# A change to a kernel

A Trainium2 kernel in raw Bass. Each change is traced through the code before it is run; then its result is given, and at the end why.

## The inputs

From the reference program:

~~~python
D_MODEL = 1024
BATCH = 1
SEQ = 512
DEPTH = 1
GRID_W = 64
CTX_LEN = 256
CTX_CHUNK = 64
N_MOD = 6
EPS = 1e-6
HG_HEADS = 8
HG_HEAD_K = 128
HG_HEAD_V = D_MODEL // HG_HEADS
HG_KEY = HG_HEADS * HG_HEAD_K
HG_VAL = HG_HEADS * HG_HEAD_V
GLA_HEADS = 4
GLA_KEY = D_MODEL // 2
GLA_VAL = D_MODEL
GLA_HEAD_K = GLA_KEY // GLA_HEADS
GLA_HEAD_V = GLA_VAL // GLA_HEADS
GLA_GATE_RANK = 16
GLA_GATE_NORMALIZER = 16.0
IN_SIZES = (HG_KEY, HG_KEY, HG_KEY, HG_VAL, HG_VAL,
            GLA_KEY, GLA_KEY, GLA_VAL, GLA_VAL, GLA_GATE_RANK, GLA_GATE_RANK,
            D_MODEL, D_MODEL)
D_IN = 3 * HG_KEY + 2 * HG_VAL + 2 * GLA_KEY + 2 * GLA_VAL + 2 * GLA_GATE_RANK + 2 * D_MODEL
PEER_HEADS = 8
PEER_N_KEYS = 128
PEER_EXPERTS = PEER_N_KEYS * PEER_N_KEYS
PEER_QUERY_DIM = 256
PEER_SUB_DIM = PEER_QUERY_DIM // 2
PEER_TOPK = 16
PEER_BLOCK = 128
DEPTH_2 = 2
N_EVEN = (DEPTH_2 + 1) // 2
N_ODD = DEPTH_2 // 2
NEG = -1e30
TINY = 1e-30
Q_BLOCK = 128
D_FF = 2816
MLA_HEADS = 8
def setup_inputs(seed=0):
    out = dict(first_inputs(seed))
    for name, value in second_inputs(seed + 1).items():
        if name != "x":
            out[name + "_2"] = value
    return out
def setup_inputs(seed=0):
    import zlib
    import numpy as np
    out = dict(_drawn_inputs(seed))
    spreads = {}
    factors = {'c_ctx': 3.71,
     'ada_b': 3.109,
     'hgrn_norm_g': 3.781,
     'gla_gk_w': 2.678,
     'gla_gk_b': 8.0,
     'gla_norm_g': 4.539,
     'norm_ffn_g': 8.0,
     'peer_wq': 3.046,
     'peer_k1': 3.13,
     'peer_k2': 3.118,
     'peer_u': 3.416,
     'peer_v': 3.049,
     'mix_norm_2': 2.823,
     'mla_q_a_norm_2': 8.0,
     'mla_kv_a_norm_2': 5.181,
     'mla_q_norm_2': 8.0,
     'mla_k_norm_2': 8.0,
     'dil_q_norm_2': 8.0,
     'dil_k_norm_2': 8.0,
     'swa_q_norm_2': 8.0,
     'swa_k_norm_2': 8.0,
     'swa_sinks_2': 112.893,
     'nsa_q_norm_2': 8.0,
     'nsa_k_norm_2': 8.0,
     'nsa_cmp_pos_2': 3.631}
    for name, (base, spread) in spreads.items():
        noise = np.random.default_rng([zlib.crc32(name.encode()), seed]).standard_normal(out[name].shape)
        drawn = base * np.exp(spread * noise) if base else spread * noise
        out[name] = jnp.asarray(drawn.astype(out[name].dtype))
    for name, factor in factors.items():
        out[name] = (out[name] * factor).astype(out[name].dtype)
    return out
~~~

## The kernel

This version passes the check below. Parts that the changes do not touch are left out, as marked.

~~~python
from contextlib import ExitStack
import numpy as np
import concourse.bass as bass
from concourse import mybir
ALU = mybir.AluOpType
ACTF = mybir.ActivationFunctionType
F32 = mybir.dt.float32
BF16 = mybir.dt.bfloat16
F32R = mybir.dt.float32r
U32 = mybir.dt.uint32
AX = mybir.AxisListType.X
NEG = -1e30
# ... lines 13 to 23 left out
ARENA = 53100
COLS = {}
_at = 0
for _n, _w in (("c", 16), ("ada_b", 48), ("mix_g", 8), ("lbl", 32), ("hg_g", 1), ("gkb", 8), ("gla_g", 2),
               ("ffn_g", 8), ("fin_g", 8), ("n1", 16), ("nm", 16), ("n2", 16), ("mqa", 2), ("mkva", 1),
               ("mq", 1), ("mk", 1), ("dq", 1), ("dk", 1), ("sq", 1), ("sk", 1), ("nq", 1), ("nk", 3),
               ("pos", 64), ("sink", 8)):
# ... lines 31 to 33 left out
CST = {}
_at = 0
for _n, _w in (("ident", 128), ("bd64", 128), ("ones", 128), ("iota", 128), ("causal", 512), ("cadd", 124),
               ("cmul", 124), ("rot", 96), ("cos", 512), ("sin", 512), ("flip", 128)):
# ... lines 38 to 41 left out
TABLES = (("swa", 8, 0, LT), ("nsa", 8, 8, LT), ("d1", 4, 0, LD1), ("d4", 4, 4, LD4), ("d16", 4, 8, LD4))
# ... lines 43 to 50 left out
    def wait_ge(self, sem, n):
        if n > self.got.get(sem.name, 0):
            self.got[sem.name] = n
            self.e.wait_ge(sem, n)
# ... lines 55 to 62 left out
def build(nc, I, out, scr, y_d, g_d, h_d, stop=None):
    with ExitStack() as ctx:
        def sem(name):
            return ctx.enter_context(nc.semaphore(name))
        arena = ctx.enter_context(nc.sbuf_tensor("arena", [128, ARENA], F32))
        base = nc.sbuf_base - 4 * ARENA
        banks = [ctx.enter_context(nc.psum_tensor(f"bank{i}", [128, 512], F32))[:, :] for i in range(8)]
        top = [0]
        def alloc(n, dt=F32):
            words = n if dt == F32 else (n * {BF16: 2, U32: 4}[dt] + 3) // 4
            a = top[0]
            top[0] += words
            assert top[0] <= ARENA, top[0]
            v = arena[:, a:a + words]
            return v if dt == F32 else v.bitcast(dt)
        n_r = [0]
        def alloc_r(n):
            top[0] += -(top[0] + base // 4) % 8
            a = top[0]
            top[0] += n
            assert top[0] <= ARENA, top[0]
            n_r[0] += 1
            return nc.alloc_sbuf_tensor_at(f"r{n_r[0]}", [128, n], F32R, offset=base + 4 * a)[:, :]
        def tiles(n, w, dt=F32):
            return [alloc(w, dt) for _ in range(n)]
# ... lines 88 to 110 left out
        acc = arena[:, ARENA - S:ARENA]
        hold = top[0]
        ident, bd64, ones, iota = (cst[:, CST[n][0]:CST[n][0] + 128] for n in ("ident", "bd64", "ones", "iota"))
# ... lines 114 to 201 left out
        def dve_normed(dve, q, dst, src, r, gain, tmp, shift=None):
            w = r.shape[1]
            for t in range(KT + 1):
# ... lines 205 to 208 left out
                if t:
                    k = t - 1
                    v = tmp[k % 4][:, 0:w]
                    hi, lo = dst[k]
# ... lines 213 to 218 left out
        def act_normed(act, q, dst, tmp, w, shift=None):
            for k in range(KT):
                act.wait_ge(s_hv, 8 * SCALED[q] + k + 1)
                if shift:
                    act.e.activation(dst[k][0], tmp[k % 4][:, 0:w], ACTF.Identity, bias=shift[k]).then_inc(s_hhi, 1)
                else:
                    act.e.activation(dst[k][0], tmp[k % 4][:, 0:w], ACTF.Copy).then_inc(s_hhi, 1)
# ... lines 226 to 252 left out
        mark = top[0]
        tmp0 = tiles(4, S)
# ... lines 255 to 257 left out
        top[0] = ARENA - 4 * LD1
        tb = tiles(2, LD1)
        ohp = tiles(2, LD1)
# ... lines 261 to 320 left out
        def pe_table(pe, i):
            for j, (t, a, b) in enumerate(chunks):
                if t == i:
                    _, nh, c0, _ = TABLES[i]
                    pe.wait_ge(s_oh[i % 2], 16 * (i // 2 + 1))
                    pe.wait_ge(s_tbc, j - 1)
                    pe.e.matmul(banks[5 + j % 2][0:nh, 0:b - a], relx[0:33, c0:c0 + nh], ohp[i % 2][0:33, a:b], start=True,
# ... lines 328 to 369 left out
        def dve_first(dve):
            dve.e.memset(eps, EPS)
            dve.e.memset(one, 1.0)
            dve.e.memset(relx[32:33, :], NEG)
            dve.wait_ge(s_cst, 32)
            dve.e.tensor_tensor(comb[0:4, :], ident[0:4, 0:2], ident[0:4, 2:4], ALU.add)
            dve.e.tensor_tensor(fg1, col("fin_g", 0, 8), col("n1", 0, 8), ALU.mult)
            for j, (nm, sc) in enumerate((("mq", 96 ** -0.5), ("dq", 0.125), ("sq", 0.125), ("nq", 0.125))):
                t = dve.e.tensor_scalar(gsc[:, j:j + 1], col(nm), sc, None, ALU.mult)
            t.then_inc(s_set, 1)
            dve.wait_ge(s_sil, 2)
            dve.e.tensor_tensor(sil4[:, :, 2:4], sil3, sil4[:, :, 0:2].bitcast(F32), ALU.subtract).then_inc(s_sil, 1)
            dve_low(dve, AHEAD)
            for b in range(5):
                if b < 4:
                    dve_low(dve, 4)
                for j, (t, a, e_) in enumerate(chunks):
                    if t == b:
                        nh = TABLES[b][1]
                        dve.wait_ge(s_tbm, j + 1)
                        dve.wait_ge(s_tab, 16 * (b - 1))
                        dve.e.tensor_copy(tb[b % 2][0:nh, a:e_], banks[5 + j % 2][0:nh, 0:e_ - a]).then_inc(s_tbc, 1)
                if b < 4:
                    dve_mod_add(dve, b, banks[4])
            dve_scaled(dve, 0, 8, "mix_g", 4)
            e0, e1 = lbt[:, 32:48], lbt[:, 48:64]
            l0, l1 = col("lbl", 0, 16), col("lbl", 16, 16)
            dve.e.tensor_tensor(lb, l0, l1, ALU.max).then_inc(s_lb, 1)
            dve.wait_ge(s_lb, 1)
            dve.e.tensor_tensor(e0, l0, lb, ALU.subtract).then_inc(s_lb, 1)
            dve.e.tensor_tensor(e1, l1, lb, ALU.subtract).then_inc(s_lb, 1)
            dve.wait_ge(s_lb, 4)
            dve.e.tensor_tensor(oml, e0, e1, ALU.add).then_inc(s_lb, 1)
            dve.wait_ge(s_lb, 5)
            dve.e.reciprocal(oml, oml).then_inc(s_lb, 1)
            dve.wait_ge(s_lb, 6)
            dve.e.tensor_tensor(lb, e0, oml, ALU.mult).then_inc(s_lb, 1)
            dve.wait_ge(s_lb, 7)
            dve.e.tensor_scalar(oml, lb, -1.0, 1.0, ALU.mult, ALU.add).then_inc(s_lb, 1)
            dve.wait_ge(s_m1, 2)
            dve.wait_ge(s_frms, 2)
            dve_normed(dve, 0, hl, xT, rx, [mod1[:, k, 0:1] for k in range(KT)], tmp0, [modt[:, k, 0:1] for k in range(KT)])
            dve.wait_ge(s_frms, 4)
            dve_normed(dve, 1, hcl, xc, rc, [mod1[:, k, 1:2] for k in range(KT)], tmp0,
                       [modt[:, k, 1:2] for k in range(KT)])
        top[0] = mark
# ... lines 416 to 431 left out
        mx1, mx2 = tiles(2, S), tiles(2, S)
        mx4, mkt = tiles(2, 768), tiles(2, 768)
        msg, mon, myb = [xflat[:, 3584:4096], alloc(S)], tiles(2, S), tiles(2, S)
# ... lines 435 to 437 left out
        cv = [sum(nv[:j]) for j in range(13)]
# ... lines 439 to 487 left out
        for j in range(12):
# ... lines 489 to 501 left out
            for d in range(2):
                in_ring(("s0", j, d), s_s0, 2 * j + d + 1)
                for g, span in enumerate(groups(j)):
                    for e_ in range(2):
                        in_ring(("st", j, d, g, e_), s_stt, 14 * j + 7 * d + span[-1] + 1)
# ... lines 507 to 562 left out
        def pe_core1(pe, j):
            for d in range(2):
                p0, p1 = pe_bank(pe, "kd", j, d, 0), pe_bank(pe, "kd", j, d, 1)
                pe.wait_ge(s_dd, 7 * (2 * j + d) + 6)
                for i in range(6):
                    o = p0[:, i * 128:(i + 1) * 128] if i < 4 else p1[:, (i - 4) * 128:(i - 3) * 128]
                    t = pe.e.transpose(o, mx4[d][:, i * 128:(i + 1) * 128], ident)
# ... lines 570 to 581 left out
        def pe_core2(pe, j):
            dv, v0 = 128 * nv[j], vcol(j)
            pe.wait_ge(s_V, 6 * (max(VAT[a] for a in VAT if a <= j) + 1))
            for d in range(2):
# ... lines 586 to 591 left out
                for g, span in enumerate(groups(j)):
                    two = [pe_bank(pe, "st", j, d, g, e_) for e_ in range(2)]
# ... lines 594 to 616 left out
        def pe_tail(pe, j):
            n = nv[j]
            for v in range(n):
                ps = pe_bank(pe, "y", j, v)
                pe.wait_ge(s_on, cv[j] + n)
                for i in range(4):
                    at = (i % (4 // n)) * 128 * n + 128 * v
                    t = pe.e.transpose(ps[:, 128 * i:128 * i + 128], mon[i * n // 4][:, at:at + 128], ident)
# ... lines 625 to 856 left out
        def dve_core2(dve, j):
            dv = 128 * nv[j]
            for d in range(2):
# ... lines 860 to 862 left out
                for g, span in enumerate(groups(j)):
                    dve.wait_ge(s_stp, n_grp[j] + d * len(groups(j)) + g + 1)
                    for n in span:
# ... lines 866 to 868 left out
                        dve.e.scalar_tensor_tensor(out=Sst[d][:, nxt, 0:dv], in0=Sst[d][:, c, 0:dv],
                                                   scalar=decs[j % 2][:, 8 * d + c:8 * d + c + 1],
                                                   in1=bank("st", j, d, g, c % 2)[:, w:w + dv], op0=ALU.mult,
# ... lines 872 to 925 left out
        top[0] = hold
        yR = [(alloc_r(S), alloc_r(S)) for _ in range(16)]
        ymR = [(alloc_r(S), alloc_r(S)) for _ in range(8)]
        tmp1 = tiles(4, S)
# ... lines 930 to 1024 left out
        top[0] = hold
        H = tiles(4, S)
        keepH = top[0]
# ... lines 1028 to 1032 left out
        keep = top[0]
# ... lines 1034 to 1049 left out
        top[0] = keep
        TC = 64
        stage = [alloc(128 * TC).rearrange("p (n t) -> p n t", n=128) for _ in range(2)]
        AB = [v.rearrange("p (j t n) -> p j t n", j=5, t=TG) for v in tiles(2, 5 * 128 * TG, BF16)]
        top[0] = keepH
        gates = tiles(4, S)
# ... lines 1056 to 1062 left out
        NE = sum(starts)
# ... lines 1064 to 1111 left out
        def pe_peer(pe):
# ... lines 1113 to 1120 left out
            for i in range(4):
# ... lines 1122 to 1129 left out
                for j in range(3):
                    t = pe.e.transpose(banks[j][:, i * 128:(i + 1) * 128], sel[:, j, :], ident)
# ... lines 1132 to 1235 left out
        def dve_select(dve, at):
            dt = [0]
            def step(t):
                dt[0] += 1
                t.then_inc(s_dt, 1)
                return dt[0]
            for i in range(4):
                for b4 in range(4):
# ... lines 1244 to 1246 left out
                    a = [step(dve.e.max(vals[:, n, 0:8], s_)) for n, _, s_ in k4]
                    b = []
                    for (n, r_, s_), a_ in zip(k4, a):
                        dve.wait_ge(s_dt, a_)
                        b.append(step(dve.e.match_replace(r_, vals[:, n, 0:8], s_, -3.0e38)))
                    for n, _, s_ in k4:
                        dve.e.max_index(idx[:, n, 0:8], vals[:, n, 0:8], s_)
                    dve_early(dve, at)
                    a = []
                    for (n, r_, _), b_ in zip(k4, b):
                        dve.wait_ge(s_dt, b_)
                        a.append(step(dve.e.max(vals[:, n, 8:16], r_)))
# ... lines 1259 to 1264 left out
                t = step(dve.e.tensor_copy(idxf, idx))
                for h4 in (range(4), range(4, 8)):
                    a = [step(dve.e.tensor_tensor(cand[:, h, :].rearrange("p (a b) -> p a b", a=16),
# ... lines 1268 to 1271 left out
                    for h, a_ in zip(h4, a):
                        dve.wait_ge(s_dt, a_)
                        b.append(step(dve.e.max(tops[:, h, 0:8], cand[:, h, :])))
                    dve_early(dve, at)
                    a = []
                    for h, b_ in zip(h4, b):
                        dve.wait_ge(s_dt, b_)
                        a.append(step(dve.e.match_replace(eqt[:, h, :], tops[:, h, 0:8], cand[:, h, :], -3.0e38)))
# ... lines 1280 to 1282 left out
                    for h, a_ in zip(h4, a):
                        dve.wait_ge(s_dt, a_)
                        b.append(step(dve.e.max(tops[:, h, 8:16], eqt[:, h, :])))
                    for h, b_ in zip(h4, b):
                        dve.wait_ge(s_dt, b_)
                        a = step(dve.e.max_index(topc[:, h, 8:16], tops[:, h, 8:16], eqt[:, h, :]))
# ... lines 1289 to 1292 left out
                a = step(dve.e.tensor_scalar(tab[:, 1, :], tc1, 15, None, ALU.bitwise_and))
                dve.wait_ge(s_dt, a)
                a = step(dve.e.tensor_copy(tabf, tab))
# ... lines 1296 to 1298 left out
                for half in range(2):
                    dve.wait_ge(s_dt, a)
                    a = step(dve.e.tensor_tensor(eq, tabf[:, half, :].unsqueeze(2).broadcast_to([128, 128, 16]), io16,
# ... lines 1302 to 1305 left out
                    a = step(dve.e.tensor_tensor(eq4, eq4, ix.unsqueeze(2).broadcast_to([128, 8, 16, 16]), ALU.mult))
                    dve_early(dve, at)
                    dve.wait_ge(s_dt, a)
                    a = step(dve.e.tensor_reduce(sel[:, half, :].unsqueeze(2), eq, AX, ALU.add))
# ... lines 1310 to 1314 left out
                a = step(dve.e.tensor_reduce(sm[:, 0:8].unsqueeze(2), sh, AX, ALU.add))
                dve.wait_ge(s_dt, a)
                a = step(dve.e.reciprocal(sm[:, 8:16], sm[:, 0:8]))
# ... lines 1318 to 1322 left out
            a = step(dve.e.tensor_copy(gT, banks[2]))
            for j in range(3):
                dve.wait_ge(s_dt, a)
                t = dve.e.tensor_copy(gs[:, j], gT.unsqueeze(2).broadcast_to([128, S, 2]))
                if j < 2:
                    a = step(t)
                    dve.wait_ge(s_dt, a)
                    a = step(dve.e.tensor_copy(gb, gs[:, j, :, 0]))
                    dve.wait_ge(s_dt, a)
                    a = step(dve.e.tensor_tensor(gT, gT, gb, ALU.subtract))
# ... lines 1333 to 1421 left out
        top[0] = hold
        tmpf = tiles(4, S)
# ... lines 1424 to 1536 left out
        class Norms:
            sq, sm, rms, out = (sem(f"norm_{n}") for n in ("square", "summed", "rms", "normed"))
            def __init__(self, tmp, items, before=None):
                self.tmp, self.items = tmp, items
                self.at = before.end() if before else 0
            def end(self):
                return self.at + len(self.items)
# ... lines 1544 to 1547 left out
            def pe_sum(self, pe, j):
                rows, mat, _, _, _, width, _ = self.items[j]
                pe.wait_ge(self.sq, self.at + j + 1)
                pe.wait_ge(self.rms, 2 * (self.at + j - 1) - 1)
                pe.e.matmul(banks[3 + j % 2][0:rows, 0:width], mat[0:rows, 0:rows], self.tmp[j % 2][0:rows, 0:width],
                            start=True, stop=True).then_inc(self.sm, 1)
            def act_norm(self, act, j):
                rows, _, n, _, _, width, _ = self.items[j]
                r = self.tmp[2 + j % 2][0:rows, 0:width]
                act.wait_ge(self.sm, self.at + j - 1)
                act.e.activation(self.tmp[j % 2][0:rows, 0:width], self.bank(j)[0:rows, 0:width], ACTF.Square).then_inc(self.sq, 1)
                act.wait_ge(self.sm, self.at + j + 1)
                act.wait_ge(self.out, self.at + j - 1)
                act.e.activation(r, banks[3 + j % 2][0:rows, 0:width], ACTF.Ln, scale=1.0 / n,
                                 bias=eps[0:rows, :]).then_inc(self.rms, 1)
                act.wait_ge(self.rms, 2 * (self.at + j) + 1)
                act.e.activation(r, r, ACTF.Exp, scale=-0.5).then_inc(self.rms, 1)
            def dve_norm(self, dve, j):
                rows, _, _, gain, dst, width, view = self.items[j]
                see = view or (lambda v: v)
                dve.wait_ge(self.rms, 2 * (self.at + j) + 2)
                dve.e.scalar_tensor_tensor(out=dst, in0=see(self.bank(j)[0:rows, 0:width]), scalar=gain[0:rows, :],
                                           in1=see(self.tmp[2 + j % 2][0:rows, 0:width]), op0=ALU.mult,
                                           op1=ALU.mult).then_inc(self.out, 1)
        def pe_by_tokens(pe, n_w, n, tok, free):
            free(pe)
            k = 0
            for _ in range(n_w):
                w = stream[n_pe[0]].shape[1]
                hi, lo = pe_weight(pe)
                for j in range(w // n):
                    c = slice(j * n, (j + 1) * n)
                    for i in range(4):
                        t = mm3(pe, banks[i][:, 0:n], [h_[k][:, tok(i)] for h_ in hR], (hi[:, c], lo[:, c]), k == 0,
                                k == KT - 1)
                    k += 1
# ... lines 1584 to 1593 stand in the diff
                    at += len(it["parts"])
                    self.turn_at.append(tt)
                    tt += (len(it["blocks"]) + 3) // 4
                self.part_at.append(at)
                self.turn_at.append(tt)
                self.pairs = []
                for j, it in enumerate(items):
                    if it["to"][0] == len(self.pairs):
                        self.pairs.append([])
                    self.pairs[it["to"][0]].append(j)
# ... lines 1604 to 1612 stand in the diff
                for a in range(n_p):
                    w = 0
                    at = [self.part_at[j + h] + a for h in range(2)]
                    for b in range(len(both[0][a][0])):
                        for h in range(2):
                            l, r, n = both[h][a][0][b]
                            pe.wait_ge(self.mx, at[h] - 2)
                            t = pe.e.matmul(banks[at[h] % 3][:, w:w + n], l, r, start=True, stop=True)
                            if b == len(both[0][a][0]) - 1:
                                t.then_inc(self.sc, 1)
                        w += n
            def pe_second(self, pe, j):
                blocks = self.items[j]["blocks"]
                pe.wait_ge(self.pr, self.at + j + 1)
                for a in range(0, len(blocks), 4):
                    g = self.turn_at[j] + a // 4
# ... lines 1629 to 1635 stand in the diff
                first, last = self.items[j]["ends"]
                pe.wait_ge(self.pt, self.turn_at[j + 2])
                if j == self.pairs[pair][0]:
                    pe.wait_ge(self.pair, self.pair_at + pair - 1)
                n_b = len(self.items[j]["blocks"])
                for b in range(n_b):
                    for h in range(2):
                        _, n, v = self.items[j + h]["blocks"][b]
                        o = banks[6 + pair % 2][64 * h:64 * h + 64, 128 * i:128 * i + 128]
                        t = pe.e.matmul(o, v, self.pts[(j + h) % len(self.pts)][0:n, 128 * b:128 * b + 128],
                                        start=first and b == 0, stop=last and b == n_b - 1)
                        if b == n_b - 1:
                            t.then_inc(self.av, 1)
            def width(self, j):
# ... lines 1650 to 1657 stand in the diff
                    act.e.activation(s_, s_, ACTF.Exp, bias=m[:, 2:3], accum_out=m[:, 3:4])
                    act.e.activation(m[:, 4:5], it["sink"], ACTF.Exp, bias=m[:, 2:3]).then_inc(self.ex, 1)
                else:
                    act.e.activation(s_, s_, ACTF.Exp, bias=m[:, 2:3]).then_inc(self.ex, 1)
            def act_second(self, act, j):
                blocks = self.items[j]["blocks"]
                pt = self.pts[j % len(self.pts)]
                act.wait_ge(self.av, self.at + j - len(self.pts) + 1)
                for a in range(0, len(blocks), 4):
                    g = self.turn_at[j] + a // 4
                    n, m = blocks[a][1], len(blocks[a:a + 4])
                    act.wait_ge(self.tr, g + 1)
                    act.e.activation(pt[0:n, 128 * a:128 * (a + m)], banks[3 + g % 3][0:n, 0:128 * m],
                                     ACTF.Copy).then_inc(self.pt, 1)
            def act_third(self, act, j, dst):
                pair = self.items[j]["to"][0]
# ... lines 1674 to 1695 stand in the diff
                    dve.wait_ge(self.sc, self.part_at[j - j % 2] + 2 * p + j % 2 + 1)
                    dve.e.tensor_tensor_reduce(sb[:, a:a + v], banks[q % 3][:, 0:v], bias, 1.0, NEG * 3, ALU.add, ALU.max,
                                               m[:, p:p + 1]).then_inc(self.mx, 1)
                    a += v
                dve.wait_ge(self.mx, self.part_at[j + 1])
                if len(it["parts"]) == 2:
                    step(dve.e.tensor_tensor(m[:, 0:1], m[:, 0:1], m[:, 1:2], ALU.max))
                    dve.wait_ge(self.st, n[0])
                if it["sink"] is not None:
# ... lines 1705 to 1749 stand in the diff
            hi, lo = sem("o_hi"), sem("o_lo")
            def __init__(self, w, oR, oT, tmp, u, at, gain):
                self.w, self.kts, self.oR, self.oT, self.tmp, self.u, self.gain = w, len(oR), oR, oT, tmp, u, gain
                self.before = at
            def weights(self):
                self.at = [weights([self.w[n]]) for n in range(8)]
            def pe(self, pe):
                u = self.u
                for n in range(8):
                    pe.wait_ge(s_x, 8 * u + n - 3 if n > 3 else 0)
                    pe_proj(pe, 1, self.kts, self.oR, banks[n % 4], lambda k: pe.wait_ge(self.lo, self.before + k + 1))
            def act(self, act):
                for k in range(self.kts):
                    act.e.activation(self.oR[k][0], self.oT[:, k, :], ACTF.Copy).then_inc(self.hi, 1)
                for n in range(8):
                    act_high(act)
                    act_updated(act, self.u, n, self.tmp, self.gain)
            def dve(self, dve):
                for k in range(self.kts):
                    dve.wait_ge(self.hi, self.before + k + 1)
                    dve.e.tensor_tensor(self.oR[k][1], self.oT[:, k, :], self.oR[k][0].bitcast(F32), ALU.subtract).then_inc(self.lo, 1)
                for n in range(8):
                    dve_low(dve)
                    dve.wait_ge(s_used, self.at[n])
                    dve.e.tensor_tensor(xT[:, n, :], banks[n % 4], xT[:, n, :], ALU.add).then_inc(s_x, 1)
                    if n:
                        dve_updated(dve, self.u, n - 1, self.tmp, self.gain)
                dve_updated(dve, self.u, 7, self.tmp, self.gain)
        top[0] = hold
# ... lines 1779 to 1788 stand in the diff
        cos, sin, rot = alloc(512), alloc(512), alloc(96)
        cq = alloc(2 * S).rearrange("p (j t) -> p j t", j=2)
        ckv, kr = alloc(S), alloc(S)
        qTa = alloc(8 * S).rearrange("p (j t) -> p j t", j=8)
        kTa = alloc(8 * S).rearrange("p (j t) -> p j t", j=8)
        Vm = alloc(4 * S).rearrange("p (i n) -> p i n", i=4)
        nb = tiles(2, S)
        top[0] = sc_at
        wqb = alloc(8 * 192).rearrange("p (h n) -> p h n", h=8)
        wkr = alloc(256)
        assert top[0] <= pts_at
        top[0] = pts_at
        wkvb = alloc(1024)
        turned = tiles(2, S)
        nb += tiles(2, S)
        assert top[0] <= pts_at + 4 * 768
        top[0] = mark_a
        T1 = [alloc(4 * 512).rearrange("p (h s) -> p h s", h=4) for _ in range(2)]
        T4 = alloc(4 * 2 * 128).rearrange("p (h j s) -> p h j s", h=4, j=2)
        dq = alloc(6 * S).rearrange("p (j t) -> p j t", j=6)
        dk = alloc(6 * S).rearrange("p (j t) -> p j t", j=6)
        dv_ = alloc(4 * 768).rearrange("p (i n) -> p i n", i=4)
        top[0] = mark_a + 5120
        oRa = [(alloc_r(S), alloc_r(S)) for _ in range(6)]
        s_lda, s_ldT4, s_ldT1 = sem("ld_mla"), sem("ld_T4"), [sem("ld_T1a"), sem("ld_T1b")]
        s_gsq, s_gsm, s_grm, s_gno = (sem(f"rank_{n}") for n in ("square", "summed", "rms", "normed"))
        s_krm, s_krc, s_qk, s_rtm, s_rts, s_vm, s_vmc, s_dv = (sem(n) for n in (
            "kr_product", "kr_copied", "qk_product", "rope_product", "rope_step", "v_product", "v_copied", "dil_v"))
        ab_used = {}
        def residues(v):
            return v.rearrange("p (t b) -> p b t", b=4)[:, :, ::-1]
        def tab_ap(name, offset, pattern):
            return bass.AP(scr.tensor, TAB_AT[name] + offset, pattern)
        na = Norms(ta, [
            (96, ones, 96, gsc[:, 0:1] if j % 2 == 0 else col("mk"), nb[j % 4][0:96, :], S, None) for j in range(16)])
# ... lines 1824 to 1830 stand in the diff
        def dilated(b, h):
            p = 64 * (h % 2)
            q_ = [dq[p:p + 64, (4 * g + h) // 2, slice(3 - b, S, 4)] for g in range(3)]
            k_ = [dk[p:p + 64, (4 * g + h) // 2, :] for g in range(3)]
            return item(
                [([(q_[0], k_[0], 512)], T1[b % 2][:, h, :]),
                 ([(q_[g], k_[g][:, residue(b)], 128) for g in (1, 2)], T4[:, h, :, :].rearrange("p j s -> p (j s)"))],
                [(128 * j, 128, dv_[:, j, 64 * h:64 * h + 64]) for j in range(4)]
                + [(512 + 128 * g, 128, dv_[:, b, 256 + 256 * g + 64 * h:320 + 256 * g + 64 * h]) for g in range(2)],
                (h // 2, h % 2, b))
        att_d = Attention(scores_a, pts_a, small_a, [dilated(b, h) for b in range(4) for h in range(4)], att_a)
        out_a = MixOut(I["abo"], oRa, oTa, ta, 4, 0, gains(*ffn_gain[1]))
        def ab_weights():
            for j in range(15):
                ab_used[j] = weights([I["abT"][j]])
            ab_used["v0"] = weights(split(I["wdv0"]))
            ab_used["v1"] = weights(split(I["wdv1"]))
            out_a.weights()
        def pool_ab(pool):
            pool.wait_ge(s_sqm, 2 * 3 + 2)
            for v, n in ((caus, "causal"), (cos, "cos"), (sin, "sin"), (rot, "rot")):
                pool.e.dma_start(v, I["cst"][:, CST[n][0]:CST[n][0] + CST[n][1]]).then_inc(s_lda, 16)
            pool.e.dma_start(wkr, I["wkr"]).then_inc(s_lda, 16)
            pool.e.dma_start(wkvb, I["wkvb"]).then_inc(s_lda, 16)
            pool.e.dma_start(wqb, I["wqb"].rearrange("h p n -> p h n")).then_inc(s_lda, 16)
            pool.wait_ge(att_a.pair, 4)
            for j, nm in enumerate(("d4", "d16")):
                pool.e.dma_start(T4[:, :, j, :], tab_ap(nm, 0, [[1, 128], [LD4, 4], [1, 128]])).then_inc(s_ldT4, 16)
            for b in range(4):
                if b > 1:
                    pool.wait_ge(att_d.mx, att_d.part_at[4 * (b - 1)])
                for h in range(4):
                    pool.e.dma_start(T1[b % 2][:, h, :],
                                     tab_ap("d1", h * LD1 + 3 - b, [[4, 128], [1, 512]])).then_inc(s_ldT1[b % 2], 16)
        def pe_ab(pe):
# ... lines 1866 to 1880 left out
            for t in range(18):
                if t < 16:
# ... lines 1883 to 1888 left out
                    else:
                        pe.wait_ge(s_krc, 1)
                        pe.e.matmul(o[0:64, :], wkvb[:, 64 * h:64 * h + 64], ckv, start=True, stop=True)
                        pe.e.matmul(o[64:96, :], ident[64:96, 64:96], kr[64:96, :], start=True, stop=True).then_inc(s_qk, 1)
# ... lines 1893 to 1905 left out
            att_a.pe(pe)
            for t in range(13):
                if t < 12:
                    if t == 0:
                        pe.wait_ge(att_a.mx, 32)
# ... lines 1911 to 1917 left out
            att_d.pe(pe)
            out_a.pe(pe)
        def act_ab(act):
# ... lines 1921 to 1946 left out
            att_a.act(act, [reverse(oTa[:, f, :]) for f in range(4)])
# ... lines 1948 to 1956 left out
            att_d.act(act, [residues(oTa[:, 4 + j, :]) for j in range(2)])
            act.wait_ge(att_a.pair, 4)
            act.wait_ge(att_d.pair, 6)
            out_a.act(act)
        def dve_ab(dve):
            dve.wait_ge(s_r, 8)
            dve_normed(dve, 4, hl, xT, ra, gains("nm", 0), ta)
            dve_low(dve, 2)
            dve.wait_ge(s_grm, 2)
            for j in range(2):
                dve.e.scalar_tensor_tensor(out=cq[:, j, :], in0=banks[j], scalar=col("mqa", j), in1=ta[2], op0=ALU.mult,
                                           op1=ALU.mult).then_inc(s_gno, 1)
            dve_low(dve)
            dve.wait_ge(s_grm, 4)
            dve.e.scalar_tensor_tensor(out=ckv, in0=banks[2], scalar=col("mkva"), in1=ra, op0=ALU.mult,
                                       op1=ALU.mult).then_inc(s_gno, 1)
            dve.wait_ge(s_lda, 112)
            for t in range(1, 18):
                if t <= 16:
                    dve.wait_ge(s_rts, 3 * (t - 1) - 9)
                    na.dve_norm(dve, t - 1)
                if t > 1:
                    j = t - 2
                    src, b, h = nb[j % 4][0:96, :], turned[j % 2][0:96, :], j // 2
                    dve.wait_ge(s_rtm, j + 1)
                    dve.e.tensor_tensor(b, banks[5 + j % 2][0:96, :], sin[0:96, :], ALU.mult).then_inc(s_rts, 1)
                    dve.e.tensor_tensor(src, src, cos[0:96, :], ALU.mult).then_inc(s_rts, 1)
                    dve.wait_ge(s_rts, 3 * j + 2)
                    dst = reverse(qTa[0:96, h, :]) if j % 2 == 0 else by_tile(kTa[0:96, h, :])
                    dve.e.tensor_tensor(dst, by_tile(src), by_tile(b), ALU.add).then_inc(s_rts, 1)
            att_a.dve(dve)
            dve.wait_ge(att_a.pair, 4)
            for j in range(12):
                dve_low(dve)
# ... lines 1991 to 1999 stand in the diff
        Ts = alloc(8 * 256).rearrange("p (h s) -> p h s", h=8)
        Tn = alloc(8 * 512).rearrange("p (h s) -> p h s", h=8)
        cm = alloc(248)
        flip = alloc(128)
        w2 = alloc(128)
# ... lines 2005 to 2016 stand in the diff
        sgc = alloc(4 * 24).rearrange("p (i n) -> p i n", i=4)
        oTc_at = top[0]
        oTc = alloc(8 * S).rearrange("p (f t) -> p f t", f=8)
        top[0] = cw1_at
        oRc = [(alloc_r(S), alloc_r(S)) for _ in range(8)]
        assert top[0] <= oTc_at
        tmp_of = {0: gates, 1: ta, 2: tmpf, 3: tc_}
        cw1 = [arena[:, cw1_at:cw1_at + 4096], arena[:, oTc_at:oTc_at + 4096]]
        s_ldc, s_ldcw = sem("ld_cd"), [sem("ld_cw1a"), sem("ld_cw1b")]
        s_z, s_blk, s_cg, s_cgel, s_ct, s_hid, s_kc, s_vcm, s_vc, s_vt, s_fl, s_sgc = (sem(f"cd_{n}") for n in (
            "z", "block", "cmp_product", "cmp_gelu", "cmp_turned", "cmp_hidden", "kc_product", "vc_product", "vc", "v",
            "gate_product", "gate"))
        cd_used = {}
        cd_order = [11, 12, 0, 1, 2, 3, 4, 5, 6, 7, 8, 9, 10]
        nc_ = Norms(tc_, [
            *((128, bd64, 64, gsc[:, 2:3], reverse(sq_[:, j, :]), S, by_tile) for j in range(4)),
            (128, bd64, 64, col("sk"), sk_, S, None),
            *((128, bd64, 64, gsc[:, 3:4], reverse(nq_[:, j, :]), S, by_tile) for j in range(4)),
            (128, bd64, 64, col("nk", 1), ks_, S, None), (128, bd64, 64, col("nk", 2), kw_, S, None),
            (128, bd64, 64, col("nk", 0), kc_, 31, None)], nd)
        def windowed(g, r, i):
            p, h, q0 = 64 * g, 4 * g + r, max(i - 1, 0)
            n = 128 * (i + 1 - q0)
            return item([([(sq_[p:p + 64, r, natural(i)], sk_[p:p + 64, 128 * q0:128 * i + 128], n)], Ts[:, h, 256 - n:256])],
                        [(128 * j, 128, vt[:, q0 + j, p:p + 64]) for j in range(i + 1 - q0)], (r, g, i),
                        sink=col("sink", h))
        def sparse(g, r, i):
            p, h, n = 64 * g, 4 * g + r, 128 * (i + 1)
            q_, to = nq_[p:p + 64, r, natural(i)], (4 + r, g, i)
            out_ = [item([([(q_, kc_[p:p + 64, :], 31)], cm[:, 31 * i:31 * i + 31])], [(0, 31, vc[0:31, p:p + 64])], to,
                         cmul=cm[:, 124 + 31 * i:155 + 31 * i], gate=sgc[:, i, 3 * h:3 * h + 1], ends=(True, False))]
            for j, kk, v0 in ((1, ks_, 128), (2, kw_, 256)):
                out_.append(item([([(q_, kk[p:p + 64, 0:n], n)], Tn[:, h, 512 - n:512])],
                                 [(128 * b, 128, vt[:, b, v0 + p:v0 + p + 64]) for b in range(i + 1)], to,
                                 gate=sgc[:, i, 3 * h + j:3 * h + j + 1], ends=(False, j == 2)))
            return out_
        att_c = Attention(scores_c, pts_c, small_c,
                          [windowed(g, r, i) for r in range(4) for i in range(4) for g in range(2)]
                          + [x for r in range(4) for i in range(4) for two in zip(sparse(0, r, i), sparse(1, r, i))
                             for x in two], att_d)
# ... lines 2057 to 2071 left out
        def pe_cd(pe):
            pe_first_two(pe, [banks[0], banks[1]], pe_h(pe, 7))
            for j in range(2):
# ... lines 2075 to 2082 left out
                for g in range(2):
                    t = pe.e.transpose(banks[6 + j][:, 31 * g:31 * g + 31], tc_[2 + j][0:31, 128 * g:128 * g + 128],
                                       ident[0:31, 0:31])
# ... lines 2086 to 2113 left out
        def act_cd(act):
# ... lines 2115 to 2146 left out
            act.wait_ge(att_c.pair, 14)
            out_c.act(act)
        def dve_cd(dve):
# ... lines 2150 to 2168 left out
            dve.wait_ge(att_c.pair, 14)
# ... lines 2170 to 2210 left out
        def _(eng):
            dve = Engine(eng)
            dve_first(dve)
# ... lines 2214 to 2244 left out
def constants():
# ... lines 2246 to 2259 left out
    put("ident", np.eye(128, dtype=f))
# ... lines 2261 to 2268 left out
    put("cmul", ok.astype(f))
# ... lines 2270 to 2286 left out
    s_, q = p % 64, np.arange(64)
    tri = np.stack([np.tile((s_[:, None] <= q[None, :])[:, None, :], (1, 4, 1)),
                    np.tile((s_[:, None] >= q[None, :])[:, None, :], (1, 4, 1))], 1)
# ... lines 2290 to 2297 left out
def lay(x, c, ctx, c_ctx, ada_w, ada_b, norm_mix_g, w_in, hgrn_lb_logits, hgrn_norm_g, gla_gk_w, gla_gk_b, gla_norm_g,
# ... lines 2299 to 2309 left out
    parts = {
# ... lines 2311 to 2321 left out
        "sink": np.tile(swa_sinks_2[0][None], (128, 1)),
    }
    o = constants()
    o["cols"] = np.concatenate([parts[n] for n in COLS], 1)
# ... lines 2326 to 2366 left out
    return {k: np.ascontiguousarray(v) for k, v in o.items()}
STOP = None
def kernel(**inputs):
# ... lines 2370 to 2373 left out
    laid = lay(**{k: _np.asarray(v) for k, v in inputs.items()})
    nc = _bacc.Bacc("TRN2", target_bir_lowering=False, num_devices=1)
    arrays, aps = {}, {}
    for name, a in laid.items():
# ... lines 2378 to 2388 left out
~~~

## The check

Each version is built for the chip and then run in the instruction-level simulator with its race detector on. The run must end, and the outputs must be finite and agree with the reference within bounds. A version can fail by a data race, a semaphore race, a deadlock, NaN or inf, wrong values, a read of memory that it has not written, or a refusal by the build. The simulator fills memory that was never written with NaN and refuses most reads of bytes that still belong to an earlier tile. The race detector takes semaphore waits and drains, with what follows from them, as order. Queue order serves between TensorE's matmuls and transposes, except in the row-tile case below; on another engine it does not order a compute instruction's write after an earlier compute instruction's read, whatever the distance. It also counts as data races, when nothing orders them, two engines on one PSUM bank and 32-partition quadrant, reads included; two matmuls from different row tiles of one tiling mode into one bank and quadrant; and two Pool instructions in which different Q7 cores both read or both write the same 16 partitions, the cores being counted from each operand's start partition. A wait on an engine's compute instruction covers its earlier compute instructions. Most reads of SBUF or PSUM bytes last written under another tensor's name are refused, padding included.

## Change 1, to the kernel above

~~~diff
--- before.py
+++ after.py
@@ -1584,10 +1584,11 @@
                 t.then_inc(s_used, 1)
         class Attention:
             sc, mx, ex, pr = (sem(f"att_{n}") for n in ("scores", "max", "exp", "prob"))
-            tr, pt, av, pair, st = (sem(f"att_{n}") for n in ("turned", "prob_t", "out", "pair", "step"))
+            tr, pt, av, pair, st, sb = (sem(f"att_{n}") for n in ("turned", "prob_t", "out", "pair", "step", "scale_step"))
             def __init__(self, scores, pts, small, items, before=None):
                 self.scores, self.pts, self.small, self.items = scores, pts, small, items
-                self.at, at, tt, self.pair_at, self.step_at = before.ends() if before else (0, 0, 0, 0, 0)
+                self.delay = 2 * (len(scores) // 2 - 1)
+                self.at, at, tt, self.pair_at, self.step_at, self.scale_at = before.ends() if before else (0, 0, 0, 0, 0, 0)
                 self.part_at, self.turn_at = [], []
                 for it in items:
                     self.part_at.append(at)
@@ -1604,9 +1605,9 @@
             def ends(self):
                 n = len(self.items)
                 return (self.at + n, self.part_at[n], self.turn_at[n], self.pair_at + len(self.pairs),
-                        self.step_at + sum(sum(self.n_steps(j)) for j in range(n)))
+                        self.count_first(n), self.count_scale(n))
             def span(self):
-                return range(0, len(self.items) + 4, 2)
+                return range(0, len(self.items) + self.delay + 2, 2)
             def pe_first(self, pe, j):
                 both = [self.items[j]["parts"], self.items[j + 1]["parts"]]
                 n_p = len(both[0])
@@ -1629,7 +1630,7 @@
                     pe.wait_ge(self.pt, g - 2)
                     for n4, (c0, n, _) in enumerate(blocks[a:a + 4]):
                         t = pe.e.transpose(banks[3 + g % 3][0:n, 128 * n4:128 * n4 + 128],
-                                           self.scores[j % 4][:, c0:c0 + n], ident)
+                                           self.scores[j % len(self.scores)][:, c0:c0 + n], ident)
                     t.then_inc(self.tr, 1)
             def pe_third(self, pe, j):
                 pair, _, i = self.items[j]["to"]
@@ -1650,8 +1651,8 @@
                 return sum(n for prods, _ in self.items[j]["parts"] for _, _, n in prods)
             def act_first(self, act, j):
                 it, m, w = self.items[j], self.small[j % len(self.small)], self.width(j)
-                s_ = self.scores[j % 4][:, 0:w]
-                act.wait_ge(self.st, self.count_first(j))
+                s_ = self.scores[j % len(self.scores)][:, 0:w]
+                act.wait_ge(self.st, self.count_first(j + 1))
                 if it["cmul"] is None and it["sink"] is None:
                     act.e.activation(s_, s_, ACTF.Exp, bias=m[:, 2:3], accum_out=m[:, 3:4]).then_inc(self.ex, 1)
                 elif it["cmul"] is None:
@@ -1674,22 +1675,20 @@
                 if j == self.pairs[pair][-1]:
                     act.wait_ge(self.av, self.at + j + 1)
                     act.e.activation(dst[pair], by_tile(banks[6 + pair % 2]), ACTF.Copy).then_inc(self.pair, 1)
-            def n_steps(self, j):
-                it = self.items[j]
-                to_exp = (len(it["parts"]) == 2) + (it["sink"] is not None) + 1
-                rest = (it["sink"] is not None) + 3 * (it["cmul"] is not None) + 1 + (it["gate"] is not None)
-                return to_exp, rest
             def count_first(self, j):
-                return self.step_at + sum(sum(self.n_steps(i)) for i in range(j)) + self.n_steps(j)[0]
+                return self.step_at + sum((len(it["parts"]) == 2) + (it["sink"] is not None) + 1 for it in self.items[:j])
+            def count_scale(self, j):
+                return self.scale_at + sum((it["sink"] is not None) + 3 * (it["cmul"] is not None) + 1
+                                           + (it["gate"] is not None) for it in self.items[:j])
             def dve_first(self, dve, j):
                 it, m, w = self.items[j], self.small[j % len(self.small)], self.width(j)
-                sb = self.scores[j % 4]
-                n = [self.step_at + sum(sum(self.n_steps(i)) for i in range(j))]
+                sb = self.scores[j % len(self.scores)]
+                n = [self.count_first(j)]
                 def step(t):
                     t.then_inc(self.st, 1)
                     n[0] += 1
                 a = 0
-                dve.wait_ge(self.tr, self.turn_at[max(j - 3, 0)])
+                dve.wait_ge(self.tr, self.turn_at[max(j - len(self.scores) + 1, 0)])
                 for p, (prods, bias) in enumerate(it["parts"]):
                     q = self.part_at[j] + p
                     v = sum(x for _, _, x in prods)
@@ -1705,45 +1704,57 @@
                     step(dve.e.tensor_tensor(m[:, 0:1], m[:, 0:1], it["sink"], ALU.max))
                     dve.wait_ge(self.st, n[0])
                 step(dve.e.tensor_scalar(m[:, 2:3], m[:, 0:1], -1.0, None, ALU.mult))
+            def dve_second(self, dve, j):
+                it, m, w = self.items[j], self.small[j % len(self.small)], self.width(j)
+                sb = self.scores[j % len(self.scores)]
+                n = [self.count_scale(j)]
+                def step(t):
+                    t.then_inc(self.sb, 1)
+                    n[0] += 1
                 dve.wait_ge(self.ex, self.at + j + 1)
                 if it["sink"] is not None:
                     step(dve.e.tensor_tensor(m[:, 3:4], m[:, 3:4], m[:, 4:5], ALU.add))
-                    dve.wait_ge(self.st, n[0])
+                    dve.wait_ge(self.sb, n[0])
                 if it["cmul"] is not None:
                     step(dve.e.tensor_tensor(sb[:, 0:w], sb[:, 0:w], it["cmul"], ALU.mult))
-                    dve.wait_ge(self.st, n[0])
+                    dve.wait_ge(self.sb, n[0])
                     step(dve.e.tensor_reduce(m[:, 3:4], sb[:, 0:w], AX, ALU.add))
-                    dve.wait_ge(self.st, n[0])
+                    dve.wait_ge(self.sb, n[0])
                     step(dve.e.tensor_scalar(m[:, 3:4], m[:, 3:4], 1e-30, None, ALU.max))
-                    dve.wait_ge(self.st, n[0])
+                    dve.wait_ge(self.sb, n[0])
                 step(dve.e.reciprocal(m[:, 5:6], m[:, 3:4]))
-                dve.wait_ge(self.st, n[0])
+                dve.wait_ge(self.sb, n[0])
                 if it["gate"] is not None:
                     step(dve.e.tensor_tensor(m[:, 5:6], m[:, 5:6], it["gate"], ALU.mult))
-                    dve.wait_ge(self.st, n[0])
+                    dve.wait_ge(self.sb, n[0])
                 dve.e.tensor_scalar(sb[:, 0:w], sb[:, 0:w], m[:, 5:6], None, ALU.mult).then_inc(self.pr, 1)
             def pe(self, pe):
                 for t in self.span():
+                    if 0 <= t - self.delay < len(self.items):
+                        self.pe_second(pe, t - self.delay)
+                        self.pe_second(pe, t - self.delay + 1)
                     if t < len(self.items):
                         self.pe_first(pe, t)
-                    if 0 <= t - 2 < len(self.items):
-                        self.pe_second(pe, t - 2)
-                        self.pe_second(pe, t - 1)
-                    if 0 <= t - 4:
-                        self.pe_third(pe, t - 4)
+                    if 0 <= t - self.delay - 2:
+                        self.pe_third(pe, t - self.delay - 2)
             def act(self, act, dst):
                 for t in self.span():
+                    if 0 <= t - self.delay < len(self.items):
+                        self.act_second(act, t - self.delay)
+                        self.act_second(act, t - self.delay + 1)
                     if t < len(self.items):
                         self.act_first(act, t)
                         self.act_first(act, t + 1)
-                    if 0 <= t - 2 < len(self.items):
-                        self.act_second(act, t - 2)
-                        self.act_second(act, t - 1)
-                    if 0 <= t - 4:
-                        self.act_third(act, t - 3, dst)
+                    if 0 <= t - self.delay - 2:
+                        self.act_third(act, t - self.delay - 1, dst)
             def dve(self, dve):
-                for j in range(len(self.items)):
-                    self.dve_first(dve, j)
+                for t in range(len(self.items) + 2):
+                    self.dve_item(dve, t)
+            def dve_item(self, dve, t):
+                if t < len(self.items):
+                    self.dve_first(dve, t)
+                if t > 1:
+                    self.dve_second(dve, t - 2)
         def item(parts, blocks, to, sink=None, cmul=None, gate=None, ends=(True, True)):
             return dict(parts=parts, blocks=blocks, to=to, sink=sink, cmul=cmul, gate=gate, ends=ends)
         class MixOut:
@@ -1779,10 +1790,12 @@
         ta = tiles(4, S)
         ra = alloc(S)
         sc_at = top[0]
+        scores_m = tiles(6, 512)
+        top[0] = sc_at
         scores_a = tiles(4, 768)
         pts_at = top[0]
         pts_a = tiles(4, 768)
-        small_a = tiles(6, 8)
+        small_a = tiles(8, 8)
         oTa = alloc(6 * S).rearrange("p (f t) -> p f t", f=6)
         mark_a = top[0]
         caus = alloc(512)
@@ -1824,7 +1837,7 @@
         nd = Norms(ta, [
             (128, bd64, 64, gsc[:, 1:2] if j < 6 else col("dk"), dq[:, j, ::-1] if j < 6 else dk[:, j - 6, :], S, None)
             for j in range(12)], na)
-        att_a = Attention( scores_a, pts_a, small_a, [
+        att_a = Attention(scores_m, pts_a, small_a, [
             item([([(qTa[0:96, h, natural(i)], kTa[0:96, h, 0:128 * (i + 1)], 128 * (i + 1))], caus[:, 384 - 128 * i:512])],
                  [(128 * j, 128, Vm[:, j, 64 * h:64 * h + 64]) for j in range(i + 1)], (h // 2, h % 2, i))
             for f in range(4) for i in range(4) for h in (2 * f, 2 * f + 1)])
@@ -1991,9 +2004,9 @@
                 nd.dve_norm(dve, j)
             dve_low(dve, 6)
             dve.wait_ge(s_ldT4, 32)
-            for j in range(16):
-                dve.wait_ge(s_ldT1[j // 4 % 2], 64 * (j // 8 + 1))
-                att_d.dve_first(dve, j)
+            for j in range(18):
+                dve.wait_ge(s_ldT1[min(j, 15) // 4 % 2], 64 * (min(j, 15) // 8 + 1))
+                att_d.dve_item(dve, j)
             dve.wait_ge(att_d.pair, 6)
             out_a.dve(dve)
         top[0] = hold
@@ -2005,12 +2018,13 @@
         tc_ = tiles(4, S)
         rcd = alloc(S)
         scores_c, pts_c = tiles(4, 512), tiles(4, 512)
-        small_c = tiles(6, 8)
+        small_c = tiles(8, 8)
         cw1_at = top[0]
         sq_ = alloc(4 * S).rearrange("p (j t) -> p j t", j=4)
         nq_ = alloc(4 * S).rearrange("p (j t) -> p j t", j=4)
         sk_, ks_, kw_, kc_ = alloc(S), alloc(S), alloc(S), alloc(31)
         vt = alloc(4 * 408).rearrange("p (i n) -> p i n", i=4)
+        scores_c += [arena[:, top[0] + a:top[0] + a + 512] for a in (0, 512)]
         blk = alloc(2 * 32 * 31).rearrange("p (j l c) -> p j l c", j=2, l=32)
         hid = alloc(4 * 31).rearrange("p (j c) -> p j c", j=4)
         vc = alloc(128)
~~~

### Trace

**1. The diff by hunk.**
- `Attention` attributes: a new semaphore `sb`. `delay = 2 * (len(scores) // 2 - 1)`. `ends()` yields six numbers.
- `span()` runs to `len(items) + delay + 2`.
- `pe_second`, `act_first` and `dve_first` index scores by `% len(self.scores)`. `act_first` waits `st` at `count_first(j + 1)`.
- `n_steps` goes; `count_first` now counts only steps before the exponential, and `count_scale` the rest.
- `dve_first` is split. `dve_second` waits `ex`, steps on `sb` and increments `pr`.
- `pe` and `act` put the second stage before the first; `dve` becomes `dve_item(t)`, which is first(t) and then second(t-2).
- Buffers: `scores_m` (6 x 512) overlays `scores_a` (4 x 768); `small_a` and `small_c` get 8 tiles; `scores_c` gains two 512-word views over `blk`.
- `att_a` uses `scores_m`, and `dve_ab` calls `att_d.dve_item` for 18 trips.

**2. Step counts.** `st` is incremented only in `dve_first`: one for two parts, one for a sink, one for the negation. `count_first(j + 1)` is the total through item j, as `act_first` needs. `sb` gets sink 1, cmul 3, reciprocal 1, gate 1, matching `count_scale`. `ends()` returns `at`, `part_at`, `turn_at`, `pair_at`, step and scale, in the order that `__init__` unpacks. These agree.

**3. Slot reuse.** With 6 slots, item j waits `tr` at `turn_at[j - 5]`, the count of turns of items up to j-6, which is the slot's previous owner. With 4 slots it is `turn_at[j - 3]`, items up to j-4. Both are exact. For `small`, tile j % 8 last belonged to item j-8, whose `dve_second` ran before `dve_first(j)`. Its last read of `m[:, 5:6]` is tied to `pr`, then PE's `tr`, which DVE waits on. No race appears here.

**4. Overlays.** `scores_m` is 3072 words, equal to 4 x 768, so it ends at `pts_at`, which does not move. The MLA item widths are at most 512. `wqb` and `wkr` share the start of that area. Their printed kind of reader is a PE product, and DVE writes scores only after `sc`, whose PE instruction covers earlier ones. `att_d` item 0 waits `tr` at `turn_at[0]`, all turns of `att_a`, before it writes `scores_a[0]`.

The `scores_c` views take 1024 of `blk`'s 1984 words. All are slices of `arena`, so the name is the same. The exact place of `att_c.pe` in `pe_cd` is left out. `oRc` reaches 8192 words from `cw1_at` and overlaps the views, but `act.wait_ge(att_c.pair, 14)` and its DVE twin precede those writes. Space grows by 16 words per phase, and the total cannot be formed.

**5. att_a, delay 4: can the engines block one another?** `len(scores_m)` is 6, so delay is 2 x (3 - 1) = 4.
- PE t=0: first(0,1). t=2: first(2,3). t=4: second(0,1), first(4,5). t=6: second(2,3), first(6,7), third(0).
- DVE: first0, first1, first2, second0, first3, second1, first4, and so on.
- PE's second(0) needs `pr` 1, which is behind DVE's first2. First2 needs `sc` of item 2, issued at PE t=2, earlier. Second(1) needs first3, also issued.
- ACT at t=4 does second(0,1), then first(4,5). DVE second2 needs `ex` of item 2, issued by ACT at t=2.
- ACT second(4) at t=8 waits `av` at 4 - 4 + 1 = 1, from PE third(0) at t=6.

A middle trip, t=16: PE second(12) needs DVE second12, which follows first14; PE issued first(14) at t=14. The last trips only drain. `att_a` runs through.

**6. att_d, delay 2: does the same hold?** `att_d` is built with `scores_a`, which is `tiles(4, 768)`. Delay is 2 x (4 // 2 - 1) = 2. Each dilated item has two parts, and `att_a` left `at` = 32 and `part_at` = 32, so `att_d.part_at` is 32, 34, 36, ...

PE, in code order:
- t=0: the guard `0 <= t - self.delay` is false; `pe_first(0)` handles items 0 and 1 and raises `sc` from 32 to 36.
- t=2: the guard `0 <= 0` holds, so `pe_second(0)` comes first, with `pe.wait_ge(self.pr, self.at + j + 1)`, that is `pr >= 33`. Only after it and `pe_second(1)` comes `pe_first(2)`.

DVE, from the 18-trip loop:
- j=0: first0. j=1: first1.
- j=2: `dve_first(2)`, then `dve_second(0)`. `dve_first(2)` waits `self.part_at[j - j % 2] + 2 * p + j % 2 + 1` = 36 + 0 + 0 + 1 = 37 on `sc`.

Only `dve_second(0)` raises `pr` to 33, and it is behind the wait for `sc >= 37`. Only `pe_first(2)` raises `sc` above 36, and it is behind the wait for `pr >= 33`. Each waits for the other.

**7. Could something else break the cycle?** `sc` is incremented only in `pe_first` and `pr` only at the end of `dve_second`, across all Attention objects, and both counters are exact at this point. The helper `wait_ge` skips a wait only when its value is 0 or less or the engine has already waited for that value or more; PE's largest earlier `pr` wait is 32 and DVE's largest `sc` wait is 36, so neither is skipped. A queued instruction cannot overtake: the Trainium skill's page on TensorE states that matmuls start in program order, with only weight loads pulled ahead, and that VectorE is strict FIFO.

The removed order in `pe` had `pe_first(t)` ahead of `pe_second(t - 2)`; the new order takes that away just where DVE begins to run two items ahead.

**8. Remaining place: att_c.** `scores_c` holds six entries, so delay is 4 and it behaves as in step 5. It comes after `att_d`.

**9. Weighing.** The cycle at `att_d`, t=2, is certain on every schedule, as it depends only on program order and counts. No earlier fault was found in `att_a`. The forecast is that PE stops at `pr >= 33` and DVE at `sc >= 37`, and the run does not end.

Verdict before the run: it deadlocks (chance of passing: 2 in 100).

### Result

The version deadlocked.

~~~text
DeadlockException: Deadlock detected!
simulate(): machine quiescent with 65 timeline(s) still parked — deadlock:
  core 0 I-1272: parked on SemWait { wait: SyncWait { sync_type: semaphore, id: 105, ant_name: Some("w_lo"), wait_mode: sem_ge_imm, wait_value: Some(518), wait_reg: None }, receive_overhead_ns: 0 }
  core 0 I-14017: parked on SemWait { wait: SyncWait { sync_type: semaphore, id: 210, ant_name: Some("att_scores"), wait_mode: sem_ge_imm, wait_value: Some(37), wait_reg: None }, receive_overhead_ns: 7 }
  core 0 I-2424: parked on SemWait { wait: SyncWait { sync_type: semaphore, id: 211, ant_name: Some("att_max"), wait_mode: sem_ge_imm, wait_value: Some(40), wait_reg: None }, receive_overhead_ns: 8 }
[cut]
~~~

## Trying a fix

Step 6 of the trace found this: `att_scores` parked at 37 is its `dve_first(2)` wait, and `att_max` at 40 is Pool waiting for `att_d.part_at[4]`. PE must issue `pe_first(t)` before `pe_second(t - self.delay)`; only that order is restored, keeping both delays and the split.

~~~diff
--- before.py
+++ after.py
@@ -1731,9 +1731,9 @@
             def pe(self, pe):
                 for t in self.span():
+                    if t < len(self.items):
+                        self.pe_first(pe, t)
                     if 0 <= t - self.delay < len(self.items):
                         self.pe_second(pe, t - self.delay)
                         self.pe_second(pe, t - self.delay + 1)
-                    if t < len(self.items):
-                        self.pe_first(pe, t)
                     if 0 <= t - self.delay - 2:
                         self.pe_third(pe, t - self.delay - 2)
~~~

At `att_d` t=2, `pe_first(2)` now raises `sc` to 40 before PE waits for `pr`; DVE can run first2, second0, first3, second1. ACT's second(0,1) needs only those. With delay 4, `pe_first(t)` needs maxima through item t-2, which earlier trips supply. Counts and space are unchanged. The main risk is a fault in `att_c`, hidden until now, chiefly the `scores_c` views over `blk`, whose readers are partly left out. Chance of passing: 88 in 100.

The patched version passed the check.

The run confirms the repair: the patch cures the cycle, though it was not run on a chip. It keeps both delays, the split and ACT's order, and gives up PE's second-before-first order at delay 4 too. "PE must issue" holds only at delay 2: step 5 shows that delay 4 drains in change 1's order as well. "ACT's second(0,1) needs only those" is false: `act.wait_ge(self.tr, g + 1)` also needs PE's `pe_second`. No separate run tested the `scores_c` views alone.

## Why change 1 failed

Each engine passes its waits in program order, so two engines that each wait ahead of giving the signal that the other waits for never proceed. The Trainium skill's TensorE page gives the order: matmuls start in program order and VectorE's queue is strict FIFO. By that rule a chip would hang too (not run). Before the change two things protected these lines: PE's order, and a DVE loop that finished each item before starting the next.

The trace in hindsight. The forecast was right. Step 6 decided it, and its counts hold on a recount. The result settles step 5's claim that `att_a` drains, since PE and DVE had both gone on to `att_d`. The patched version, which keeps the six-tile overlays and ACT's second-before-first order, bears out steps 3 and 4 under this check. Step 8 was not run in the failing order: the failing run stopped before `att_c`, and the patched version runs it with `pe_first` ahead. Step 4's remarks on the readers of `wqb` and `wkr`, and its case for the views over `blk`, rest partly on left-out lines. PE's wait for `pr` 33 is not among the printed lines of the message; it rests on step 6's program order.

To carry over. When a software pipeline's stages are reordered on one engine and its depth depends on a buffer count, run the first trips for every depth in use: here the order drained at delay 4 and locked at delay 2, because DVE ran its first stage two items ahead of its second, and at delay 2 PE had not yet issued the scores of the item two ahead.
